# A change to a kernel

A Trainium2 kernel in raw Bass. Each change is traced through the code before it is run; then its result is given, and at the end why.

## The inputs

From the reference program:

~~~python
D_MODEL = 1024
BATCH = 1
SEQ = 256
DEPTH = 2
D_FF = 2816
FFN_RESID = 0.5
EPS = 1e-6
GM_WIDTH = 512
GM_GROUPS = 4
GM_GROUP_DIM = GM_WIDTH // GM_GROUPS
GM_CHUNK = 128
MLA_HEADS = 8
MLA_Q_RANK = 384
MLA_KV_RANK = 256
MLA_NOPE = 64
MLA_ROPE = 32
MLA_QK_DIM = MLA_NOPE + MLA_ROPE
MLA_V = 64
MLA_WIDTH = MLA_HEADS * MLA_V
ROPE_THETA = 10000.0
Q_BLOCK = 128
SSD_HEADS = 8
SSD_HEAD_DIM = 64
SSD_INNER = SSD_HEADS * SSD_HEAD_DIM
SSD_GROUPS = 2
SSD_STATE = 128
SSD_CONV = 4
SSD_CHUNK = 128
SSD_CONV_DIM = SSD_INNER + 2 * SSD_GROUPS * SSD_STATE
N_BRANCH = 3
BRANCH_WIDTH = 512
IN_WIDTHS = (2 * GM_WIDTH, MLA_Q_RANK, MLA_KV_RANK, MLA_ROPE, SSD_INNER, SSD_CONV_DIM, SSD_HEADS, N_BRANCH * D_MODEL)
IN_COLS = sum(IN_WIDTHS)
IN_OFFSETS = tuple(int(v) for v in np.cumsum(IN_WIDTHS)[:-1])
GRID_W = 64
CTX_LEN = 256
N_MIXERS = 4
MIX_RET, MIX_NAT, MIX_POOL, MIX_SWA = 0, 1, 2, 3
N_RET = len(range(MIX_RET, DEPTH, N_MIXERS))
NEG_INF = -1e30
ROPE_BASE = 10000.0
def setup_inputs(seed=0):
    out = dict(first_inputs(seed))
    for name, value in second_inputs(seed + 1).items():
        if name != "x":
            out[name + "_2"] = value
    return out
def setup_inputs(seed=0):
    import zlib
    import numpy as np
    out = dict(_drawn_inputs(seed))
    spreads = {}
    factors = {'gm_v_norm': 7.884,
     'mla_q_norm': 8.0,
     'mla_kv_norm': 6.185,
     'mla_q_gain': 8.0,
     'mla_k_gain': 8.0,
     'ssd_conv_b': 3.112,
     'b_mod_2': 6.347,
     'norm_g_2': 8.0,
     'ret_gn_g_2': 8.0,
     'nat_rpb_2': 64.0,
     'final_norm_g_2': 8.63}
    for name, (base, spread) in spreads.items():
        noise = np.random.default_rng([zlib.crc32(name.encode()), seed]).standard_normal(out[name].shape)
        drawn = base * np.exp(spread * noise) if base else spread * noise
        out[name] = jnp.asarray(drawn.astype(out[name].dtype))
    for name, factor in factors.items():
        out[name] = (out[name] * factor).astype(out[name].dtype)
    return out
~~~

## The kernel

This version passes the check below. Parts that the changes do not touch are left out, as marked.

~~~python
from contextlib import ExitStack
import concourse.bass as bass
from concourse import mybir
F32 = mybir.dt.float32
F32R = mybir.dt.float32r
I32 = mybir.dt.int32
ALU = mybir.AluOpType
ACT = mybir.ActivationFunctionType
AX = mybir.AxisListType.X
P = 128
D = 1024
KD = D // P
SEQ = 256
DEPTH = 2
DFF = 2816
KF = DFF // P
GROUPS = DFF // 256
# ... lines 18 to 21 left out
NEG = -1e30
# ... lines 23 to 29 stand in the diff
PART = SLAB // 2
# ... lines 31 to 50 left out
KINDS = {
    "pe": {"projected": "xbc dtp zp uvp cqp ckvp gp bp qp kvp wop rqp rkp rvp rgp rwp nqp nkp nvp nwp",
           "turned": "turn ty xst bt wst qkt cols modtp", "scores": "sc rap", "probs_turned": "ptp nptp", "neighbour_scores": "nsp",
# ... lines 54 to 65 stand in the diff
        for kind, stages in kinds.items() for stage in stages.split()}
class Ledger:
    def __init__(self, nc, ctx, known):
# ... lines 69 to 75 stand in the diff
        return self.sems[name]
# ... lines 77 to 90 left out
    def inc(self, stage, *key, also=(), frees=None):
        name = f"{self.name}_{KIND.get((self.name, stage), stage)}"
        n = self.l.count[name] = self.l.count.get(name, 0) + 1
        for event in ((stage, *key), *also):
            self.l.events[event] = (name, n)
        if frees is not None:
            self.l.freed[frees] = (name, n)
        return self.l.sem(name), 1
    def at(self, *event):
        return self.l.value(event)
class Slabs:
    def __init__(self):
        self.items, self.index, self.parts, self.part_index = [], {}, [], {}
    def add(self, key, src, kt, n, by_columns=False):
# ... lines 105 to 116 left out
        self.halves, self.loads, self.steps, self.sums, self.rows, self.turns, self.columns = [], {}, {}, {}, {}, {}, {}
        for name, parts in MOD_PARTS.items():
# ... lines 119 to 147 left out
        for half in range(2):
# ... lines 149 to 152 left out
        for half in range(2):
            s.add((("cq", l), half), rows(m, 4 * half, 4, CQ, 384), 4, 384)
        for half in range(2):
# ... lines 156 to 164 left out
        def gate(br, n):
            wide(("g", l, br, n), m, GATES + D * br + 512 * n, 512)
        def branch(br, n):
            s.add(("b", l, br, n), rows(w["w_branch"][l, br], 0, 4, 512 * n, 512), 4, 512)
# ... lines 169 to 182 left out
        for half in range(2):
# ... lines 184 to 189 left out
        for i, part in enumerate("qk"):
            s.add(("r" + part, h), rows(m, 0, KD, 1024 * i + 256 * h, 256), KD, 256, by_columns=True)
        for i, part in enumerate("vg"):
# ... lines 193 to 199 left out
    for i, part in enumerate("qk"):
# ... lines 201 to 204 left out
    for half in range(2):
# ... lines 206 to 209 left out
def build(nc, w, consts, out, known):
    slabs = plan(w)
    mods = Modulation(slabs, w)
    with ExitStack() as ctx:
        L = Ledger(nc, ctx, known)
        base = [nc.sbuf_base + 64 & ~63]
        def place(name, shape, dt=F32, off=None):
            size = 4
            for x in shape[1:]:
                size *= x
            size = (size + 63) // 64 * 64
            if off is None:
                off = base[0]
                base[0] += size
            return nc.alloc_sbuf_tensor_at(name, list(shape), dt, offset=off)
# ... lines 225 to 228 left out
        X = place("X", [P, 4, D])
        cols = place("cols", [P, 4, P])
# ... lines 231 to 234 left out
        aff = place("aff", [P, KD, 2])
# ... lines 236 to 239 left out
        bsum = cols[:, 3, 80:96]
# ... lines 241 to 248 stand in the diff
            t = nc.alloc_sbuf_tensor_at(name, list(shape), dt, offset=A0 + off)
            return t
        xn = arena("xn", [P, 4, D], 0)
        junk_v = arena("junk_v", [P, 512], -4 * KB)
        junk_a = arena("junk_a", [P, 512], -2 * KB)
        rowt = arena("rowt", [P, 4, P], 24 * KB)
# ... lines 255 to 260 stand in the diff
        gcol = vgain[:, 0:48]
        grow = vgain[0:48, P:2 * P]
        gb = nc.alloc_sbuf_tensor_at("gb", [P, 2, D], F32, offset=A0 - 16 * KB)
        def barena(name, shape, off, dt=F32):
            return nc.alloc_sbuf_tensor_at(name, list(shape), dt, offset=B0 + off)
        xr = barena("xr", [P, 8, 259], 0)
        cv = barena("cv", [P, 8, 256], 9 * KB)
# ... lines 268 to 271 left out
        st = barena("st", [P, 512], 29 * KB)
# ... lines 273 to 277 left out
        cq = barena("cq", [P, 2, 384], 45 * KB)
        ckv = barena("ckv", [P, 2, 296], 48 * KB)
        wT = barena("wT", [P, 4, P], 51 * KB)
# ... lines 281 to 293 left out
        qkT = [barena(f"qkT{i}", [P, 512], 2 * i * KB) for i in range(3)]
        pr = barena("pr", [P, 2, 384], 51 * KB)
        pT = [barena(f"pT{i}", [P, 384], 37 * KB + 1536 * i) for i in range(2)]
        yb = barena("yb", [P, 2, 512], 75 * KB)
# ... lines 298 to 310 left out
        Y = arena("Y", [P, 4, D], 54 * KB)
# ... lines 312 to 316 left out
        nv = arena("nv", [P, 4, D], 24 * KB)
        nbias = arena("nbias", [P, 16, 6 * 64], 40 * KB)
        npT = [arena(f"npT{i}", [P, 2, 4, 256], (72 + 8 * i) * KB) for i in range(2)]
        gbn = arena("gbn", [P, 1, D], 88 * KB)
        nt = arena("nt", [P, 512], 72 * KB)
        npr = [arena(f"npr{i}", [P, 2, 512], (64 + 4 * i) * KB) for i in range(2)]
        npr += [barena(f"npr{2 + i}", [P, 2, 512], 4 * i * KB) for i in range(2)]
        fg = arena("fg", [P, D], 70 * KB)
        fo = arena("fo", [P, 2, D], 74 * KB)
# ... lines 326 to 337 stand in the diff
            return cols[:, table, row:row + n]
# ... lines 339 to 427 left out
# ... lines 428 to 435 stand in the diff
                    pe.wait_ge(*L.reader_of(L.held[u]))
                L.held[u] = key
                return bank[u]
            def mm3(ps, lh, ll, rh, rl, start, stop):
# ... lines 440 to 450 stand in the diff
                            m = pe.matmul(ps[o:o + 32, :], ones[:, 0:32], macc[c % 2][:, who if who in whos_of(c) else 0, 512 * half:512 * half + 512],
                                          start=True, stop=True, skip_group_check=True)
                    m.then_inc(*e.inc("modp", c))
# ... lines 454 to 460 stand in the diff
            def split_ready(key, part):
                pe.wait_ge(*e.at("hi", key, part))
                pe.wait_ge(*e.at("lo", key, part))
                return part_views(key, part)[1:]
            def feature_major_arriving(key, T, units, xh, xl, norm, ring):
                w = {0: split_ready(key, 0)}
                held = [new(*u, ring=ring) for u in units]
                for k in range(KD):
                    pe.wait_ge(*e.at("xT", norm, k))
                    for mc in range(2):
# ... lines 471 to 477 left out
                        if k == KD - 1:
                            also = [("used", key, mc)]
                            if len(units) == 2 or mc == 1:
# ... lines 481 to 487 stand in the diff
                u = 0
                for mc in range(2):
                    wh, wl = split_ready(key, mc)
                    if T == 512 or mc == 0:
                        ps = new(*units[u], ring=ring)
                    o = 0 if T == 512 else mc * 256
                    for k in range(KD):
                        m = mm3(ps[:, o:o + T], wh[:, k, :], wl[:, k, :], xh[:, k, 0:T], xl[:, k, 0:T],
                                k == 0, k == KD - 1)
                    if T == 512 or mc == 1:
                        m.then_inc(*e.inc(*units[u], also=[("used", key, mc)]))
# ... lines 499 to 505 stand in the diff
                        pe.wait_ge(*e.at("hidden", *hidden(k0)))
                    wh, wl = split_ready(key, part)
                    kt, n = wh.shape[1], wh.shape[2]
                    last = k0 + kt == total
                    for t in tiles:
                        if ps[t] is None:
                            ps[t] = new(*name, t, ring=ring)
                        for k in range(kt):
                            if norm and t == tiles[0]:
                                pe.wait_ge(*e.at("xT", norm, k0 + k))
                            m = mm3(ps[t][:, 0:n], xh[:, k0 + k, t * P:(t + 1) * P], xl[:, k0 + k, t * P:(t + 1) * P],
                                    wh[:, k, :], wl[:, k, :], k0 + k == 0, k0 + k == total - 1)
                        if last:
                            m.then_inc(*e.inc(*name, t, also=[("used", key, part)] if t == tiles[-1] else []))
                    if not last:
# ... lines 521 to 527 stand in the diff
# ... lines 528 to 530 left out
                    for key in keys:
                        for part in range(slabs.items[slabs.index[key]][4]):
# ... lines 533 to 540 left out
                            used = [("used", key, part)] if t == tiles[-1] else []
                            if k == total:
# ... lines 543 to 549 stand in the diff
                for key in keys[:len(keys) - by_tile]:
                    k0 = rows_by(key, name, ps, xh, xl, k0, total, norm=norm, ring=ring)
                if by_tile:
                    rows_by_tile(keys[len(keys) - by_tile:], name, ps, xh, xl, k0, total, ring, ahead_of_tile)
            def turn_in(name, T, ready):
# ... lines 555 to 559 left out
                for tiles in groups:
# ... lines 561 to 574 stand in the diff
                    for j in range(per):
                        if u * per + j >= chunks:
                            break
                        c = u * per + j
                        for t in tiles_of(T):
                            pe.wait_ge(*e.at(*ready, t))
                            m = pe.transpose(ps[:, j * T + t * P:j * T + (t + 1) * P],
                                             src[:, t, c * P:(c + 1) * P], ident)
                    m.then_inc(*e.inc("ty", name, u))
            def gate_row(l):
                pe.wait_ge(*e.at("gcol", l))
                ps = new("growp", l)
                m = pe.transpose(ps[0:48, 0:P], gcol, ident)
# ... lines 588 to 614 stand in the diff
# ... lines 615 to 618 left out
# ... lines 619 to 628 stand in the diff
                    ps = gate_banks(br, n)
# ... lines 630 to 655 stand in the diff
                    m.then_inc(*e.inc("yd", l, c))
                def head_turned(h):
# ... lines 658 to 664 stand in the diff
                                             qk[:, t, 8 * i + h, :], ident)
                    m.then_inc(*e.inc("qkt", l, h))
                def attention(i):
                    if -1 <= i < HEADS - 1:
                        head_turned(i + 1)
# ... lines 670 to 698 stand in the diff
                        turn_y(("cq", l), cq, 3, 256, ("cqn", l))
# ... lines 700 to 757 left out
                branch(0, 1, ytT[1])
# ... lines 759 to 765 stand in the diff
                m.then_inc(*e.inc("yo", l))
                gate(1, 1, 2)
# ... lines 768 to 776 stand in the diff
                gate_part(2, 1, g21, 3)
                pe.wait_ge(*e.at("yT", ("c", l), 3))
                branch(2, 0, ytT[0])
# ... lines 780 to 786 stand in the diff
# ... lines 787 to 789 left out
                        m.then_inc(*e.inc("ty", ("m", l), u))
                merged_turned(0)
                branch(2, 1, ytT[0])
# ... lines 793 to 799 stand in the diff
                pe.wait_ge(*e.at("yT", ("m", l), 3))
                rows_by((("wo", l, 0), 1), ("wop", l, 0), wo[0], *xT[256], 4, 8)
                rows_by_tile([(("wo", l, 1), 1)], ("wop", l, 1), wo[1], *xT[256], 4, 8)
# ... lines 803 to 871 left out
            for j in range(4):
# ... lines 873 to 884 stand in the diff
                                      nk[64 * s:64 * s + 64, p, 256 * half:256 * half + 256], start=True, stop=True)
                        if half:
                            m.then_inc(*e.inc("nsp", i, s))
# ... lines 888 to 894 stand in the diff
            def pair_attended(p):
                if p == 0:
                    pe.wait_ge(*e.at("nv", 1, 3))
# ... lines 898 to 904 stand in the diff
                                      npT[p % 2][:, s, j, :], start=j == 0, stop=j == 3, skip_group_check=True)
# ... lines 906 to 912 stand in the diff
                    pair_scores(i)
                if 3 <= i < 19:
# ... lines 915 to 924 stand in the diff
            rows_by((("nw", 1), 0), ("nwp", 1), nw[1], *xT[256], 2, 8, (1,))
            pe.wait_ge(*e.at("yn", 7))
            rows_by((("nw", 0), 1), ("nwp", 0), nw[0], *xT[256], 4, 8)
            rows_by_tile([(("nw", 1), 1)], ("nwp", 1), nw[1], *xT[256], 4, 8)
# ... lines 929 to 938 left out
        def ahead(until, key):
            parts = slabs.items[idx[key]][4]
            until(slabs.part_index[key, parts - 1] + NSPLIT - 1)
# ... lines 942 to 949 left out
        def _(act):
# ... lines 951 to 1024 left out
            def mod_rows(name, at):
                if (name, at) in mods.rows:
# ... lines 1027 to 1031 left out
                    act.wait_ge(*e.at("modp", c))
# ... lines 1033 to 1041 stand in the diff
                        if (g * (T // 256) + i) >= 2:
                            g2, i2 = divmod(g * (T // 256) + i - 2, T // 256)
                            act.wait_ge(*e.at("hidden", name, g2, i2))
                        A(sg[:, b, :], unit("gate", name, g, i)[:, :], ACT.Silu).then_inc(*e.inc("sg", name, g, i, frees=("gate", name, g, i)))
                    mod_rows(name, 2 * g)
# ... lines 1047 to 1059 stand in the diff
                        act.wait_ge(*e.at("growp", l))
                        A(grow, unit("growp", l)[0:48, 0:P], ACT.Copy).then_inc(*e.inc("grow", l, frees=("growp", l)))
# ... lines 1062 to 1168 left out
                def gate(br, n, step):
                    for part in range(4):
                        attention(step + part, (("g", l, br, n), part // 2), part % 2)
# ... lines 1172 to 1382 left out
        def _(dve):
# ... lines 1384 to 1523 left out
            def gate_columns(l):
                dve.wait_ge(*e.at("modc", PARTS * l + 8))
                for j in range(3):
                    for who in range(2):
# ... lines 1528 to 1533 stand in the diff
                    ahead(until, (name, "gate", g))
# ... lines 1535 to 1542 stand in the diff
                        dve.wait_ge(*e.at("up", name, g, i))
                        TT(sg[:, b, :], sg[:, b, :], unit("up", name, g, i)[:, :], ALU.mult).then_inc(*e.inc("ht", name, g, i, frees=("up", name, g, i)))
                    if T == 512 and name in MOD_PARTS and g == 7:
                        dve.wait_ge(*e.at("modp", MOD_PARTS[name][-1]))
                    for i in range(per):
                        b = (g * per + i) % 2
# ... lines 1549 to 1555 stand in the diff
                def rows(t, n=1):
                    dve.wait_ge(*e.at("down", name, n, t))
# ... lines 1558 to 1583 left out
                V.tensor_copy(cols[:, i, 0:ROWS[i]], unit("cols", i)[:, 0:ROWS[i]])\
# ... lines 1585 to 1753 left out
                    V.tensor_copy(csc, unit("csp", l, c)[:, 0:16]).then_inc(*e.inc("csc", l, c, frees=("csp", l, c)))
# ... lines 1755 to 1827 left out
                def gate(br, n, step, between=lambda part: None):
                    for part in range(4):
                        attention(step + part, (("g", l, br, n), part // 2), part % 2)
                        between(part)
# ... lines 1832 to 2081 left out
                        m = V.tensor_reduce(small[:, o + s:o + s + 1], unit("nsp", i, s)[:, 256:512], AX, ALU.max)
# ... lines 2083 to 2131 left out
            dve.wait_ge(L.sem("fg_landed"), 16)
# ... lines 2133 to 2137 left out
        def _(pool):
            e = Signals(L, "pool")
            minus_half = bsum[:, 8:9]
# ... lines 2141 to 2146 stand in the diff
                    nc.gpsimd.tensor_tensor(small[:, 8 + t:9 + t], small[:, t:t + 1], minus_half, ALU.pow)\
# ... lines 2148 to 2164 left out
            def gate(name, dst, l, j, whos, free):
                pool.wait_ge(*e.at(*free))
                pool.wait_ge(L.sem("gate_rows_written"), 16 * (l + 1))
                for who in range(whos):
                    pool.dma_start(dst[:, who, :], wide_row(gate_rows[l, j, who], D)).then_inc(L.sem("gate_landed"), 16)
                gates_read[0] += 16 * whos
                L.events[("gb", name)] = ("gate_landed", gates_read[0])
# ... lines 2172 to 2174 left out
            small_loads()
# ... lines 2176 to 2181 stand in the diff
                if l:
                    pool.wait_ge(*e.at("gvn", l - 1, 1))
                pool.wait_ge(*e.at("modtp", MOD_PARTS["f1", l][-1]))
# ... lines 2185 to 2196 left out
                rstd(("qk", l, 1), small[:, 240:256], small[:, 224:240], 16)
# ... lines 2198 to 2208 stand in the diff
            pool.dma_start(rcst[:, :], consts["rcst"]).then_inc(L.sem("rcst_landed"), 16)
# ... lines 2210 to 2215 left out
            def three_heads(t, n):
                y, x = stripe(Y, n, t), stripe(X, n, t)
                pool.wait_ge(*e.at("Y", 2, n, t))
                nc.gpsimd.tensor_tensor(y, y, stripe(gbm, n, t // 2), ALU.mult).then_inc(*e.inc("Yg", 2, n, t))
                pool.wait_ge(*e.at("Yg", 2, n, t))
                nc.gpsimd.tensor_tensor(x, x, y, ALU.add).then_inc(*e.inc("X3", "r", t, n))
            pool.wait_ge(*e.at("gb", ("r",)))
            for n in range(2):
# ... lines 2224 to 2231 stand in the diff
            rpb = w["nat_rpb_2"]
            after = [("nqp", 3), ("nkp", 1, 1), ("nkp", 3, 1), ("nvp", 0, 3)]
            for q4 in range(4):
# ... lines 2235 to 2243 left out
                bv = nbias[:, 4 * q4:4 * q4 + 4, :].rearrange("p h (a c) -> p (h a) c", c=64)
# ... lines 2245 to 2251 stand in the diff
_INS = ["x", "positions", "ffn1_norm", "ffn1_w_in", "ffn1_w_out", "mix_norm", "w_in", "gm_v_norm", "gm_w_s", "gm_b_s",
# ... lines 2253 to 2267 left out
    first = np.clip(c - 8, 0, 48)
# ... lines 2269 to 2303 left out
~~~

## The check

Each version is built for the chip and then run in the instruction-level simulator with its race detector on. The run must end, and the outputs must be finite and agree with the reference within bounds. A version can fail by a data race, a semaphore race, a deadlock, NaN or inf, wrong values, a read of memory that it has not written, or a refusal by the build. The simulator fills memory that was never written with NaN and refuses most reads of bytes that still belong to an earlier tile.

## Change 1, to the kernel above

~~~diff
--- before.py
+++ after.py
@@ -23,7 +23,10 @@
 UV, CQ, CKV, ZC, XBC, DT, GATES = 0, 1024, 1408, 1696, 2208, 3232, 3240
 BANKS = 8
 SHORT, LONG = (0, 1, 2, 3), (4, 5, 6, 7)
+PAIRS, DOWNS, TURNS, MODS, PARAMS = (0, 1, 2, 3, 4, 5), (2, 3, 4, 5), (0, 1, 2, 3, 6, 7, 4, 5), (6, 7), (6, 7, 4)
 ALL, TURNED, VALUES = tuple(range(8)), (4, 5), (6, 7)
+RINGS = {"all": ALL, "short": SHORT, "long": LONG, "turned": TURNED, "values": VALUES, "pairs": PAIRS, "downs": DOWNS,
+         "turns": TURNS, "mods": MODS, "params": PARAMS}
 NRAW = 3
 NSPLIT = 4
 SLAB = 2048
@@ -54,12 +57,12 @@
            "attended": "op nop rop", "scan_sums": "csb csp cbp spp", "scan_out": "yd stp yo"},
     "act": {"projection_kept": "xr z uv cq ckv xs btok q kv rqc rkc rv rg Y0 nq nk nv gate_rows",
             "columns_hi": "xv xh yh qkT pT rah", "gate_row": "grow", "parameters": "sincos lge alog scc_half scc", "mod_rows": "modrow",
-            "probs": "pr npr", "probs_kept": "npT", "attended_hi": "yna", "scan": "cv dte expE expc st wexp", "squares": "ssa xn qkq"},
+            "lows_kept": "glow ulow", "probs": "pr npr", "probs_kept": "npT", "attended_hi": "yna", "scan": "cv dte expE expc st wexp", "squares": "ssa xn qkq"},
     "dve": {"parameters": "cols_copied angles lgx lg ctx_ready modc", "columns_hi": "xhv", "columns_lo": "xT yT ral rvl", "attended_lo": "yn",
             "scan_in": "dtr dtn conv daU csc dec wlog rope", "scan_weights": "diff_half cbm MT xdd ra",
             "scan_rows": "yd_in yo_in yc gvn cqn ckn ya qkr rn ry",
             "merged": "merged mtmp", "attention_max": "nmax nnm", "probs_scaled": "nps", "attended": "yb_head",
-            "residual": "X X3 sgg nt Y Yg", "mean_square": "ms", "gate_cols": "gcol", "norm_cols": "aff wT"},
+            "residual": "X X3 sgg nt Y Yg", "mean_square": "ms", "gate_cols": "gcol", "norm_cols": "aff wT", "sums_kept": "gsum usum"},
     "pool": {"rstd": "rstd", "three_heads": "Yg X3", "padding": "xr0", "keys_rope": "kpe", "bias": "nbias"},
 }
 KIND = {(engine, stage): kind for engine, kinds in KINDS.items()
@@ -69,7 +72,7 @@
         self.nc, self.ctx, self.known = nc, ctx, known
         self.events, self.count, self.sems = {}, {}, {}
         self.bank_of, self.freed, self.params = {}, {}, 16
-        self.held, self.units = {}, {ring: 0 for ring in (ALL, SHORT, LONG, TURNED, VALUES)}
+        self.held, self.units = {}, dict.fromkeys(RINGS, 0)
     def sem(self, name):
         if name not in self.sems:
             self.sems[name] = self.ctx.enter_context(self.nc.semaphore(name))
@@ -241,8 +244,9 @@
         gate_rows = nc.dram_tensor("gate_rows", [DEPTH, 3, 2, D], F32, kind="Internal").ap()
         R0 = base[0]
         KB = 1024
-        xT = {512: (place("xTh", [P, KD, 512], F32R), place("xTl", [P, KD, 512], F32R)),
-              256: (place("xTh256", [P, KD, 256], F32R, off=R0), place("xTl256", [P, KD, 256], F32R, off=R0 + 8 * KB))}
+        xT = {512: (place("xTh", [P, KD, 512], F32R), place("xTl", [P, KD, 512], F32R))}
+        xT256 = place("xT256", [P, KD, 2, 256], F32R, off=R0)
+        xT[256] = xT256[:, :, 0, :], xT256[:, :, 1, :]
         A0 = base[0]
         B0 = A0 - 16 * KB
         def arena(name, shape, off, dt=F32):
@@ -255,6 +259,8 @@
         hh = arena("hh", [P, KF * 512], 0, F32R)
         hl = arena("hl", [P, KF * 512], 44 * KB, F32R)
         sg = arena("sg", [P, 2, 512], 88 * KB)
+        us = arena("us", [P, 2, 512], 66 * KB)
+        glow, ulow = arena("glow", [P, 512], 70 * KB), arena("ulow", [P, 512], 22 * KB)
         mraw = [arena(f"mraw{i}", [P, 2, D], (28 + 8 * i) * KB) for i in range(2)]
         macc = [arena(f"macc{i}", [P, 2, D], (72 + 8 * i) * KB) for i in range(2)]
         modrow = vgain
@@ -326,12 +332,17 @@
         ident = cst[:, C_IDENT:C_IDENT + P]
         upper = cst[:, C_U:C_U + P]
         ones = cst[:, C_ONES:C_ONES + P]
-        bank = [ctx.enter_context(nc.psum_tensor(f"bank{i}", [P, 512], F32)) for i in range(BANKS)]
+        banks = ctx.enter_context(nc.psum_tensor("bank", [P, BANKS, 512], F32))
+        bank = [banks[:, i, :] for i in range(BANKS)]
         mod_landed = [ctx.enter_context(nc.semaphore(f"mod{i}_landed")) for i in range(2)]
         landed = [ctx.enter_context(nc.semaphore(f"raw{i}_landed")) for i in range(NRAW)]
         block = ctx.enter_context(nc.Block())
         def unit(*key):
             return bank[L.known.bank_of[key]] if L.known else bank[0]
+        def halves_of(*key):
+            u = L.known.bank_of[(*key, 0)] if L.known else 0
+            both = banks[:, u:u + 2, :].rearrange("p m (a t) -> p m a t", a=2)
+            return both[:, :, 0, :], both[:, :, 1, :]
         def rY(h):
             return rY3 if h == 3 else (rYh, rYl)
         def col(table, row, n=1):
@@ -428,8 +439,8 @@
         @block.tensor
         def _(pe):
             e = Signals(L, "pe")
-            def new(*key, ring=ALL):
-                u = ring[L.units[ring] % len(ring)]
+            def new(*key, ring="all"):
+                u = RINGS[ring][L.units[ring] % len(RINGS[ring])]
                 L.units[ring] += 1
                 L.bank_of[key] = u
                 if u in L.held:
@@ -440,11 +451,12 @@
                 pe.matmul(ps, lh, rh, start=start, stop=False, skip_group_check=True)
                 pe.matmul(ps, lh, rl, start=False, stop=False, skip_group_check=True)
                 return pe.matmul(ps, ll, rh, start=False, stop=stop, skip_group_check=True)
-            def mod_sums(name, at):
+            def mod_sums(name, at, T):
+                ring = "mods" if T == 256 else "all"
                 if (name, at) in mods.sums:
                     c = mods.sums[name, at]
                     pe.wait_ge(*e.at("mod_step", c, KD - 1))
-                    ps = new("modp", c)
+                    ps = new("modp", c, ring=ring)
                     for half in range(2):
                         for who in range(2):
                             o = 64 * half + 32 * who
@@ -454,7 +466,7 @@
                 if (name, at) in mods.turns:
                     c = mods.turns[name, at]
                     pe.wait_ge(*e.at("modrow", c))
-                    ps = new("modtp", c)
+                    ps = new("modtp", c, ring=ring)
                     for j in range(4):
                         m = pe.transpose(ps[:, j * P:(j + 1) * P], modrow[:, j * P:(j + 1) * P], ident)
                     m.then_inc(*e.inc("modtp", c))
@@ -481,7 +493,28 @@
                                 m.then_inc(*e.inc(*units[mc % len(units)], also=also))
                             else:
                                 m.then_inc(*e.inc(*also[0]))
-            def feature_major(key, T, units, xh, xl, norm=None, ring=ALL):
+            def mm2(ps, k, wh, wl):
+                x = xT256[:, k, :, :].rearrange("p a t -> p (a t)")
+                pe.matmul(ps[:, :], wh[:, k, :], x, start=k == 0, stop=False, skip_group_check=True)
+                return pe.matmul(ps[:, 256:512], wl[:, k, :], xT256[:, k, 0, :], start=False, stop=k == KD - 1,
+                                 skip_group_check=True)
+            def feature_pairs(key, u, norm=None):
+                w, ps = {}, {}
+                order = [(mc, k) for mc in range(2) for k in range(KD)]
+                if norm:
+                    order = [(0, 0), (0, 1), (1, 0), (1, 1)] + [(mc, k) for k in range(2, KD) for mc in range(2)]
+                for mc, k in order:
+                    if norm and mc == 0:
+                        pe.wait_ge(*e.at("xT", norm, k))
+                    if mc not in w:
+                        w[mc] = split_ready(key, mc)
+                        ps[mc] = new(*u, mc, ring="pairs")
+                    m = mm2(ps[mc], k, *w[mc])
+                    if k == KD - 1 and mc == 0:
+                        m.then_inc(*e.inc("used", key, mc))
+                    elif k == KD - 1:
+                        m.then_inc(*e.inc(*u, also=[("used", key, mc)]))
+            def feature_major(key, T, units, xh, xl, norm=None, ring="all"):
                 if norm:
                     feature_major_arriving(key, T, units, xh, xl, norm, ring)
                     return
@@ -499,7 +532,7 @@
                         u += 1
                     else:
                         m.then_inc(*e.inc("used", key, mc))
-            def rows_by(key, name, ps, xh, xl, k0, total, parts=None, hidden=None, norm=None, ring=ALL):
+            def rows_by(key, name, ps, xh, xl, k0, total, parts=None, hidden=None, norm=None, ring="all"):
                 tiles = sorted(ps)
                 for part in parts or range(slabs.items[slabs.index[key]][4]):
                     if hidden:
@@ -521,7 +554,7 @@
                         m.then_inc(*e.inc("used", key, part))
                     k0 += kt
                 return k0
-            def rows_by_tile(keys, name, ps, xh, xl, k0, total, ring=ALL, ahead_of_tile=lambda t: None):
+            def rows_by_tile(keys, name, ps, xh, xl, k0, total, ring="all", ahead_of_tile=lambda t: None):
                 tiles = sorted(ps)
                 for t in tiles:
                     ahead_of_tile(t)
@@ -543,7 +576,7 @@
                                 m.then_inc(*e.inc(*name, t, also=used))
                             elif used:
                                 m.then_inc(*e.inc("used", key, part))
-            def token_major(keys, name, tiles, xh, xl, by_tile=0, ring=ALL, norm=None, ahead_of_tile=lambda t: None):
+            def token_major(keys, name, tiles, xh, xl, by_tile=0, ring="all", norm=None, ahead_of_tile=lambda t: None):
                 ps = dict.fromkeys(tiles)
                 total = sum(slabs.items[slabs.index[k]][2] for k in keys)
                 k0 = 0
@@ -561,14 +594,14 @@
                     for half in range(2):
                         ks = range(4 * half, 4 * half + 4)
                         if len(ps) < KD:
-                            ps += [new("turn", name, k) for k in ks]
+                            ps += [new("turn", name, k, ring="turns" if T == 256 or name == ("g1", 0) else "all") for k in ks]
                         for t in tiles:
                             pe.wait_ge(*e.at(*ready, t, half))
                             for k in ks:
                                 m = pe.transpose(ps[k][:, t * P:(t + 1) * P], xn[:, t, k * P:(k + 1) * P], ident)
                                 if t == order[-1]:
                                     m.then_inc(*e.inc("turn", name, k))
-            def turn_y(name, src, chunks, T, ready, ring=ALL):
+            def turn_y(name, src, chunks, T, ready, ring="all"):
                 per = 512 // T
                 for u in range((chunks + per - 1) // per):
                     ps = new("ty", name, u, ring=ring)
@@ -588,27 +621,34 @@
                 m.then_inc(*e.inc("growp", l))
             def ffn(name, T):
                 turn_in(name, T, ("xn", name))
+                L.units["pairs"] = 0
+                if name == ("g1", 0):
+                    L.units["all"] = 0
                 for g in range(GROUPS):
                     for half, part in enumerate(("gate", "up")):
                         if g == 9 and half == 1 and name in GATES_OF:
                             gate_row(GATES_OF[name])
-                        feature_major((name, part, g), T, [(part, name, g, i) for i in range(T // 256)], *xT[T],
-                                      norm=name if g + half == 0 else None)
+                        first = name if g + half == 0 else None
+                        if T == 256:
+                            feature_pairs((name, part, g), (part, name, g), first)
+                        else:
+                            feature_major((name, part, g), T, [(part, name, g, i) for i in range(2)], *xT[T], norm=first)
                         if name == ("f1", 0) and g + half == 0:
                             turn_parameters()
-                        mod_sums(name, 2 * g + half)
+                        mod_sums(name, 2 * g + half, T)
                 hv = (hh[:, 0:KF * T].rearrange("p (k t) -> p k t", t=T),
                       hl[:, 0:KF * T].rearrange("p (k t) -> p k t", t=T))
+                ring = "downs" if T == 256 else "all"
                 for n in range(2):
                     ps = dict.fromkeys(tiles_of(T))
                     k0 = 0
                     for d in range(6 if n == 0 else 4):
                         k0 = rows_by((name, "down", n, d), ("down", name, n), ps, *hv, k0, KF,
-                                     hidden=(lambda k: (name, k // 2, T // 256 - 1)) if n == 0 else None)
-                        mod_sums(name, 22 + 6 * n + d)
-                rows_by_tile([(name, "down", 1, d) for d in (4, 5)], ("down", name, 1), ps, *hv, k0, KF)
+                                     hidden=(lambda k: (name, k // 2, T // 256 - 1)) if n == 0 else None, ring=ring)
+                        mod_sums(name, 22 + 6 * n + d, T)
+                rows_by_tile([(name, "down", 1, d) for d in (4, 5)], ("down", name, 1), ps, *hv, k0, KF, ring=ring)
             def turn_rows(i):
-                ps = new("cols", i)
+                ps = new("cols", i, ring="params" if i else "all")
                 m = pe.transpose(ps[:, 0:ROWS[i]], rowt[0:ROWS[i], i, :], ident[0:ROWS[i], 0:ROWS[i]])
                 m.then_inc(*e.inc("cols", i))
             def turn_parameters():
@@ -619,10 +659,10 @@
             turn_rows(0)
             def mixers(l):
                 nm = ("mx", l)
-                def project(name, units, norm=None):
-                    token_major([((name, l), 0), ((name, l), 1)], units, range(2), *xT[256], norm=norm)
+                def project(name, units, norm=None, ring="all"):
+                    token_major([((name, l), 0), ((name, l), 1)], units, range(2), *xT[256], norm=norm, ring=ring)
                 def gate_banks(br, n):
-                    return {t: new("gp", l, br, n, t, ring=LONG if br else ALL) for t in range(2)}
+                    return {t: new("gp", l, br, n, t, ring="long" if br else "all") for t in range(2)}
                 def gate_part(br, n, ps, part):
                     rows_by((("g", l, br, n), part // 2), ("gp", l, br, n), ps, *xT[256], 2 * part, 8, (part % 2,))
                 def gate(br, n, step=-6):
@@ -630,26 +670,26 @@
                     for part in range(4):
                         gate_part(br, n, ps, part)
                         attention(step + part)
-                def branch(br, n, yT, ring=SHORT):
+                def branch(br, n, yT, ring="short"):
                     token_major([("b", l, br, n)], ("bp", l, br, n), range(2), *yT, ring=ring)
                 def scan_sums(c):
                     pe.wait_ge(*e.at("daU", l, c))
                     for h2 in range(2):
-                        ps = new("csb", l, c, h2, ring=VALUES if c else ALL)
+                        ps = new("csb", l, c, h2, ring="values" if c else "all")
                         m = pe.matmul(ps[:, :], ones, E_[:, 4 * h2:4 * h2 + 4, :], start=True, stop=True)
                         m.then_inc(*e.inc("csb", l, c, h2))
-                    ps = new("csp", l, c, ring=TURNED if c else ALL)
+                    ps = new("csp", l, c, ring="turned" if c else "all")
                     m = pe.matmul(ps[:, 0:8], upper, small[:, 32 + 8 * c:40 + 8 * c], start=True, stop=True)
                     m = pe.matmul(ps[:, 8:16], ones, small[:, 32 + 8 * c:40 + 8 * c], start=True, stop=True)
                     m.then_inc(*e.inc("csp", l, c))
-                    ps = new("cbp", l, c, ring=TURNED if c else ALL)
+                    ps = new("cbp", l, c, ring="turned" if c else "all")
                     for g in range(2):
                         m = pe.matmul(ps[:, g * P:(g + 1) * P], cv[:, 4 + g, c * P:(c + 1) * P],
                                       cv[:, 6 + g, c * P:(c + 1) * P], start=True, stop=True)
                     m.then_inc(*e.inc("cbp", l, c))
                 def scan_inside(c):
                     pe.wait_ge(*e.at("MT", l, c))
-                    ps = new("yd", l, c, ring=SHORT if c else ALL)
+                    ps = new("yd", l, c, ring="short" if c else "all")
                     for h in range(8):
                         m = pe.matmul(ps[:, h * 64:(h + 1) * 64], E_[:, h, :], xdt[:, h * 64:(h + 1) * 64],
                                       start=True, stop=True)
@@ -658,7 +698,7 @@
                     if h == 0:
                         for t in range(2):
                             pe.wait_ge(*e.at("qkr", l, t))
-                    ps = new("qkt", l, h, ring=SHORT)
+                    ps = new("qkt", l, h, ring="short")
                     for i in range(2):
                         for t in range(2):
                             m = pe.transpose(ps[0:QK, 256 * i + t * P:256 * i + (t + 1) * P],
@@ -670,29 +710,31 @@
                     if 0 <= i < HEADS:
                         h = i
                         pe.wait_ge(*e.at("qkT", l, h))
-                        ps, a = new("sc", l, h, ring=SHORT), qkT[h % 3]
+                        ps, a = new("sc", l, h, ring="short"), qkT[h % 3]
                         m = pe.matmul(ps[:, 0:P], a[0:QK, 0:P], a[0:QK, 256:384], start=True, stop=True)
                         m = pe.matmul(ps[:, 256:512], a[0:QK, P:256], a[0:QK, 256:512], start=True, stop=True)
                         m.then_inc(*e.inc("sc", l, h))
                     if 1 <= i <= HEADS:
                         h = i - 1
                         pe.wait_ge(*e.at("pr", l, h))
-                        ps = new("ptp", l, h, ring=SHORT)
+                        ps = new("ptp", l, h, ring="short")
                         for j in range(3):
                             m = pe.transpose(ps[:, j * P:(j + 1) * P], pr[:, h % 2, j * P:(j + 1) * P], ident)
                         m.then_inc(*e.inc("ptp", l, h))
                     if 2 <= i < HEADS + 2:
                         h = i - 2
                         pe.wait_ge(*e.at("pT", l, h))
-                        ps, a = new("op", l, h, ring=SHORT), pT[h % 2]
+                        ps, a = new("op", l, h, ring="short"), pT[h % 2]
                         v0, v1 = (vv[:, t, h, :] for t in range(2))
                         m = pe.matmul(ps[:, 0:64], a[:, 0:P], v0, start=True, stop=True)
                         m = pe.matmul(ps[:, 64:128], a[:, P:2 * P], v0, start=True, stop=False)
                         m = pe.matmul(ps[:, 64:128], a[:, 2 * P:3 * P], v1, start=False, stop=True)
                         m.then_inc(*e.inc("op", l, h))
                 turn_in(nm, 256, ("xn", nm))
-                project("cq", ("cqp", l), nm)
-                project("ckv", ("ckvp", l))
+                L.units["pairs"] = 0
+                project("cq", ("cqp", l), nm, ring="pairs")
+                project("ckv", ("ckvp", l), ring="pairs")
+                L.units["all"] = 4
                 for i in range(4):
                     feature_major(("xbc", l, i), 256, [("xbc", l, i)], *xT[256])
                     if i == 1:
@@ -759,7 +801,7 @@
                 gate(1, 0, -2)
                 scan_inside(1)
                 pe.wait_ge(*e.at("st", l))
-                ps = new("yo", l, ring=SHORT)
+                ps = new("yo", l, ring="short")
                 for g in range(2):
                     m = pe.matmul(ps[:, g * 256:(g + 1) * 256], cv[:, 6 + g, P:2 * P],
                                   st[:, g * 256:(g + 1) * 256], start=True, stop=True)
@@ -768,9 +810,9 @@
                 gate(2, 0, 6)
                 g21 = gate_banks(2, 1)
                 gate_part(2, 1, g21, 0)
-                turn_y(("b", l), yb, 4, 256, ("yb", l), SHORT)
+                turn_y(("b", l), yb, 4, 256, ("yb", l), "short")
                 gate_part(2, 1, g21, 1)
-                turn_y(("c", l), z, 4, 256, ("yc", l), SHORT)
+                turn_y(("c", l), z, 4, 256, ("yc", l), "short")
                 pe.wait_ge(*e.at("yT", ("b", l), 1))
                 branch(1, 0, ytT[1])
                 gate_part(2, 1, g21, 2)
@@ -780,7 +822,7 @@
                 branch(1, 1, ytT[1])
                 def merged_turned(n):
                     for u in range(2 * n, 2 * n + 2):
-                        ps = new("ty", ("m", l), u, ring=LONG)
+                        ps = new("ty", ("m", l), u, ring="long")
                         for j in range(2):
                             for t in range(2):
                                 pe.wait_ge(*e.at("mg", l, n, t))
@@ -793,7 +835,7 @@
                 pe.wait_ge(*e.at("yT", ("m", l), 1))
                 wo = {}
                 for n in range(2):
-                    wo[n] = {t: new("wop", l, n, t, ring=SHORT) for t in range(2)}
+                    wo[n] = {t: new("wop", l, n, t, ring="short") for t in range(2)}
                     rows_by((("wo", l, n), 0), ("wop", l, n), wo[n], *xT[256], 0, 8)
                     if n == 0:
                         merged_turned(1)
@@ -873,12 +915,12 @@
                 feature_major(("nq", j), 256, [("nqp", j)], *xT[512], norm=("n",) if j == 0 else None)
             for j in range(4):
                 feature_major(("nk", j), 512, [("nkp", j, i) for i in range(2)], *xT[512])
-            token_major([(("nv", 0), 0), (("nv", 0), 1)], ("nvp", 0), range(4), *xT[512], ring=LONG)
+            token_major([(("nv", 0), 0), (("nv", 0), 1)], ("nvp", 0), range(4), *xT[512], ring="long")
             pe.wait_ge(*e.at("nq", 3))
             pe.wait_ge(*e.at("nk", 3, 1))
             def pair_scores(i):
                 p, t = divmod(i, 2)
-                ps = [new("nsp", i, s, ring=SHORT) for s in range(2)]
+                ps = [new("nsp", i, s, ring="short") for s in range(2)]
                 for half in range(2):
                     for s in range(2):
                         m = pe.matmul(ps[s][:, 256 * half:256 * half + 256], nq[64 * s:64 * s + 64, p, t * P:(t + 1) * P],
@@ -888,7 +930,7 @@
             def pair_turned(i):
                 for s in range(2):
                     pe.wait_ge(*e.at("nps", i, s))
-                    ps = new("nptp", i, s, ring=TURNED)
+                    ps = new("nptp", i, s, ring="turned")
                     for j in range(4):
                         m = pe.transpose(ps[:, j * P:(j + 1) * P], npr[i % 4][:, s, j * P:(j + 1) * P], ident)
                     m.then_inc(*e.inc("nptp", i, s))
@@ -898,7 +940,7 @@
                 for t in range(2):
                     for s in range(2):
                         pe.wait_ge(*e.at("npT", 2 * p + t, s))
-                ps = new("nop", p, ring=VALUES)
+                ps = new("nop", p, ring="values")
                 for j in range(4):
                     for s in range(2):
                         m = pe.matmul(ps[64 * s:64 * s + 64, 0:256], nv[:, j, (2 * p + s) * 64:(2 * p + s) * 64 + 64],
@@ -906,7 +948,7 @@
                 m.then_inc(*e.inc("nop", p))
             for i in range(2):
                 pair_scores(i)
-            token_major([(("nv", 1), 0), (("nv", 1), 1)], ("nvp", 1), range(4), *xT[512], ring=LONG)
+            token_major([(("nv", 1), 0), (("nv", 1), 1)], ("nvp", 1), range(4), *xT[512], ring="long")
             nw = {}
             for i in range(2, 20):
                 if i < 16:
@@ -915,10 +957,10 @@
                     pair_turned(i - 3)
                 if i == 17:
                     pe.wait_ge(*e.at("yn", 3))
-                    nw[0] = {t: new("nwp", 0, t, ring=SHORT) for t in range(2)}
+                    nw[0] = {t: new("nwp", 0, t, ring="short") for t in range(2)}
                     rows_by((("nw", 0), 0), ("nwp", 0), nw[0], *xT[256], 0, 8)
                 if i == 18:
-                    nw[1] = {t: new("nwp", 1, t, ring=SHORT) for t in range(2)}
+                    nw[1] = {t: new("nwp", 1, t, ring="short") for t in range(2)}
                     rows_by((("nw", 1), 0), ("nwp", 1), nw[1], *xT[256], 0, 8, (0,))
                 if i >= 5 and i % 2:
                     pair_attended((i - 5) // 2)
@@ -1033,9 +1075,20 @@
                     if c:
                         act.wait_ge(*e.at("modtp", c - 1))
                     A(modrow[:, :], unit("modp", c)[:, :], ACT.Copy).then_inc(*e.inc("modrow", c, frees=("modp", c)))
+            def low_half(dst, part, name, g, stage, summed):
+                act.wait_ge(*e.at(part, name, g))
+                if g:
+                    act.wait_ge(*e.at(summed, name, g - 1))
+                A(dst.rearrange("p (m t) -> p m t", m=2), halves_of(part, name, g)[1], ACT.Copy).then_inc(*e.inc(stage, name, g))
+                L.freed[(part, name, g, 1)] = L.events[(stage, name, g)]
             def ffn(name, T, nxt):
                 for g in range(GROUPS):
-                    for i in range(T // 256):
+                    if T == 256:
+                        ahead(until, (name, "gate", g))
+                        low_half(glow, "gate", name, g, "glow", "gsum")
+                        act.wait_ge(*e.at("gsum", name, g))
+                        A(sg[:, g % 2, :], sg[:, g % 2, :], ACT.Silu).then_inc(*e.inc("sg", name, g, 0))
+                    for i in range(T // 256 if T == 512 else 0):
                         ahead(until, (name, "gate", g))
                         act.wait_ge(*e.at("gate", name, g, i))
                         b = (g * (T // 256) + i) % 2
@@ -1047,13 +1100,15 @@
                     if name == ("f1", 0):
                         parameters(g)
                     ahead(until, (name, "up", g))
+                    if T == 256:
+                        low_half(ulow, "up", name, g, "ulow", "usum")
                     for i in range(T // 256):
                         b = (g * (T // 256) + i) % 2
                         o = (g * (T // 256) + i) * 512
                         act.wait_ge(*e.at("ht", name, g, i))
                         if T == 512 and name in MOD_PARTS and g == 7 and i == 0:
                             act.wait_ge(*e.at("mod_step", MOD_PARTS[name][-1], KD - 1))
-                        A(hh[:, o:o + 512], sg[:, b, :], ACT.Copy).then_inc(*e.inc("hhi", name, g, i))
+                        A(hh[:, o:o + 512], (sg if T == 512 else us)[:, b, :], ACT.Copy).then_inc(*e.inc("hhi", name, g, i))
                     mod_rows(name, 2 * g + 1)
                     if g == 9 and name in GATES_OF:
                         l = GATES_OF[name]
@@ -1528,6 +1583,13 @@
                         m = TS(gcol[:, 16 * j + 8 * who:16 * j + 8 * who + 8],
                                modc[:, l, (j * 3 + 2) * 8:(j * 3 + 3) * 8, who], 1.0 if j == 1 else 0.5, None, ALU.mult)
                 m.then_inc(*e.inc("gcol", l))
+            def summed(dst, low, part, name, g, kept, stage):
+                dve.wait_ge(*e.at(kept, name, g))
+                if stage == "usum" and g >= 2:
+                    dve.wait_ge(*e.at("hidden", name, g - 2, 0))
+                TT(dst.rearrange("p (m t) -> p m t", m=2), halves_of(part, name, g)[0],
+                   low.rearrange("p (m t) -> p m t", m=2), ALU.add).then_inc(*e.inc(stage, name, g))
+                L.freed[(part, name, g, 0)] = L.events[(stage, name, g)]
             def ffn(name, T, l=0, j=0, whos=(), nxt=None):
                 per = T // 256
                 for g in range(GROUPS):
@@ -1535,8 +1597,15 @@
                     if name == ("f1", 0):
                         parameters(g)
                     mod_steps(name, 2 * g)
+                    if T == 256:
+                        summed(sg[:, g % 2, :], glow, "gate", name, g, "glow", "gsum")
                     ahead(until, (name, "up", g))
-                    for i in range(per):
+                    if T == 256:
+                        summed(us[:, g % 2, :], ulow, "up", name, g, "ulow", "usum")
+                        dve.wait_ge(*e.at("usum", name, g))
+                        dve.wait_ge(*e.at("sg", name, g, 0))
+                        TT(us[:, g % 2, :], us[:, g % 2, :], sg[:, g % 2, :], ALU.mult).then_inc(*e.inc("ht", name, g, 0))
+                    for i in range(per if T == 512 else 0):
                         b = (g * per + i) % 2
                         o = (g * per + i) * 512
                         dve.wait_ge(*e.at("sg", name, g, i))
@@ -1549,7 +1618,8 @@
                         o = (g * per + i) * 512
                         dve.wait_ge(*e.at("ht", name, g, i))
                         dve.wait_ge(*e.at("hhi", name, g, i))
-                        TT(hl[:, o:o + 512], sg[:, b, :], hh[:, o:o + 512].bitcast(F32), ALU.subtract).then_inc(*e.inc("hidden", name, g, i))
+                        TT(hl[:, o:o + 512], (sg if T == 512 else us)[:, b, :], hh[:, o:o + 512].bitcast(F32), ALU.subtract)\
+                            .then_inc(*e.inc("hidden", name, g, i))
                     mod_steps(name, 2 * g + 1)
                     if g == 8 and name in GATES_OF:
                         gate_columns(GATES_OF[name])
@@ -2141,6 +2211,11 @@
             def rstd(name, dst, src, n):
                 pool.wait_ge(*e.at("ms", name))
                 nc.gpsimd.tensor_tensor(dst, src, minus_half.to_broadcast([P, n]), ALU.pow).then_inc(*e.inc("rstd", name))
+            def mod_steps(name, at):
+                pass
+            def products(name):
+                for at in range(34):
+                    mod_steps(name, at)
             def norm(name, T):
                 for t in tile_order(name, T):
                     pool.wait_ge(*e.at("ms", name, t))
@@ -2176,6 +2251,7 @@
             for l in range(DEPTH):
                 if l:
                     norm(("f1", l), 256)
+                products(("f1", l))
                 norm(("mx", l), 256)
                 pool.wait_ge(*e.at("turn", ("mx", l), KD - 1))
                 nc.gpsimd.memset(xr[:, :, 0:3], 0.0).then_inc(*e.inc("xr0", l))
@@ -2198,11 +2274,16 @@
                 for c in range(2):
                     rstd(("yc", l, c), small[:, 218:220], small[:, 216:218], 2)
                 norm(("f2", l), 256)
+                products(("f2", l))
+            def steps(name):
+                for at in range(34):
+                    mod_steps(name, at)
             def gate_rows_out(l):
                 pool.wait_ge(*e.at("grow", l))
                 pool.dma_start(gate_rows[l].rearrange("j w (k p) -> (j w k) p", p=P), grow[:, :])\
                     .then_inc(L.sem("gate_rows_written"), 16)
             norm(("g1", 0), 512)
+            steps(("g1", 0))
             gate_rows_out(0)
             gate(("g1", 0), gb, 0, 0, 2, ("up", ("g1", 0), GROUPS - 1, 1))
             norm(("r",), 512)
@@ -2224,8 +2305,10 @@
                 for t in range(4):
                     three_heads(t, n)
             norm(("g2", 0), 512)
+            steps(("g2", 0))
             gate(("g2", 0), gb, 0, 2, 2, ("up", ("g2", 0), GROUPS - 1, 1))
             norm(("g1", 1), 512)
+            steps(("g1", 1))
             gate_rows_out(1)
             gate(("g1", 1), gb, 1, 0, 2, ("up", ("g1", 1), GROUPS - 1, 1))
             norm(("n",), 512)
@@ -2245,7 +2328,8 @@
                 nc.gpsimd.tensor_tensor(bv, bv, mask, ALU.add).then_inc(*e.inc("nbias", q4))
             gate(("n",), gbn, 1, 1, 1, ("nvp", 0, 3))
             norm(("g2", 1), 256)
-            gate(("g2", 1), gb, 1, 2, 1, ("up", ("g2", 1), GROUPS - 1, 0))
+            products(("g2", 1))
+            gate(("g2", 1), gb, 1, 2, 1, ("up", ("g2", 1), GROUPS - 1))
             pool.dma_start(fg[:, :], wide_row(w["final_norm_g_2"], D)).then_inc(L.sem("fg_landed"), 16)
             norm(("last",), 256)
     return L
~~~

### Trace

1. Hunks in order.
 - Ring tuples and `RINGS`; `self.units = dict.fromkeys(RINGS, 0)`.
 - `KINDS` gains `lows_kept` (ACT) and `sums_kept` (DVE) semaphores.
 - `xT[256]` becomes two views of one `xT256` tile at `R0`.
 - New arena tiles `us` (66 KB), `glow` (70 KB), `ulow` (22 KB).
 - One PSUM tensor `banks`, with views `bank[i]`, and `halves_of`.
 - PE: named rings; `mod_sums` takes T; `mm2` and `feature_pairs`; ring choices in turns, downs, params, cq and ckv.
 - ACT: `low_half`, and `ffn` with T=256 uses it.
 - DVE: `summed`, and `ffn` with T=256 uses it.
 - Pool: empty `mod_steps`, `products`, `steps`; the last gate call waits on `("up", ("g2", 1), GROUPS - 1)`.

2. `xT256` is 8*2*256*4 = 16 KB at `R0`. The old pair took 8 KB + 8 KB from `R0`. `B0 = A0 - 16 * KB` is `R0 + 16 KB`, because the 512 pair takes 32 KB. The footprint is the same.

3. Does `mm2` compute the three products? With `wh` it streams 512 columns `[xh | xl]`, so columns 0:256 hold wh·xh and 256:512 hold wh·xl. The second matmul adds wl·xh to 256:512. At k=0 only the first has `start=True`. The Trainium skill's PSUM page says that clears bits over the whole bank, then the write sets them; the second, without start, then adds. For k=1 to 7 both add. The sum of the halves is the old `mm3` result. The view `"p a t -> p (a t)"` merges contiguous dims, and 512 fp32 is one bank.

4. Banks for T=256. `L.units["pairs"] = 0`, two banks per unit in a ring of six: gate0 takes 0,1; up0 takes 2,3; gate1 takes 4,5; up1 takes 0,1. The pairs are adjacent, so `banks[:, u:u + 2, :]` is right. Group 10: gate10 is unit 20, banks 4,5; up10 is unit 21, banks 0,1.

5. Could a bank be refilled while a half is still read? ACT's `low_half` frees key `(...,1)` at its own event, yet DVE's `summed` reads both banks afterwards. The first bank of the pair is freed by `gsum` or `usum`, and `new(*u, mc, ring="pairs")` takes mc=0 first, so PE has waited on DVE before it reaches the odd bank. For downs (2,3,4,5) the count moves by 4 per ffn, so bank 2 (usum 9) comes before 3, and 4 (gsum 10) before 5. For turns, 0 comes before 1. The odd banks are covered by queue order on PE. ACT and DVE do not collide in a bank: `dve.wait_ge(*e.at(kept, name, g))` puts DVE after ACT within a unit. The other unit in flight has other banks.

6. Operands of `summed`: one PSUM input and one SBUF input, output in SBUF, fp32. The skill's PSUM page allows one PSUM tensor input to VectorE. ACT reads PSUM and writes SBUF fp32. Legal.

7. Buffer reuse within the ffn. `glow`: ACT waits `gsum` of g-1 before rewriting. `ulow`: likewise with `usum`. `us[:, g % 2]`: DVE waits `hidden` of g-2, which itself waited on `hhi` of g-2, the ACT reader. `sg[:, g % 2]`: its previous reader was the DVE multiply `ht` of g-2; DVE waited on `ht` of g-2 before the subtract. First trip g=0: `glow(0)` waits only on `gate(0)`, the matmul output.

8. Space beside neighbours. For T=256 `hh` is 22*256*4 = 22 KB, spanning 0 to 22 KB, and `hl` spans 44 to 66 KB. `ulow` is 22 to 24 KB, `us` 66 to 70 KB, `glow` 70 to 72 KB. `mraw` spans 28 to 44 KB, `macc` 72 to 88 KB, `sg` 88 to 92 KB. No overlap among those. `npr0` and `npr1` (64 to 72 KB) were read by PE transposes before `gate(0)` of g2, so that use is ordered by PE. `vgain`'s offset is in left-out lines.

9. One more tile starts at 70 KB: `fg = arena("fg", [P, D], 70 * KB)`, 4 KB, spanning 70 to 74 KB. `glow` is its lower half. Its writer is `pool.dma_start(fg[:, :], wide_row(w["final_norm_g_2"], D))`, straight after `gate(("g2", 1), gb, 1, 2, 1, ("up", ("g2", 1), GROUPS - 1))`. Is that DMA ordered after the last use of `glow`, in group 10 of ("g2", 1)?

10. On Pool, `gate` waits on the `up` event of group 10, on `gate_rows_written`, and issues a DMA into `gb` without waiting for it. Then comes the `fg` DMA. `products(("g2", 1))` is a loop of `pass`. So the only recent wait is PE's `up(10)`.

11. What does PE `up(10)` imply? Bank waits: unit 21 reuses banks 0,1 of unit 18, which is gate9, so `gsum(9)` and `glow(9)` are done. Weight waits: `split_ready` wants hi and lo of up10. ACT's and DVE's `ahead(until, (name, "gate", g))` reaches the gate's last part plus `NSPLIT - 1` = 3; up10 has 8*256/1024 = 2 parts, so its splits are queued before `low_half(glow, ...)` on ACT and before `summed(sg..., glow, ...)` on DVE. So nothing PE waited on follows `glow(10)` or `gsum(10)`.

12. `glow(10)` is an ACT write into 70 to 72 KB, waiting on `gate(10)` and `gsum(9)`. `gsum(10)` is a DVE read of it. Neither precedes `up(10)` by any semaphore, and neither waits for `fg_landed`: the printed wait `dve.wait_ge(L.sem("fg_landed"), 16)` stands in the later output code. So the DMA write of `fg` is unordered against both. Before the change 70 to 74 KB lay above `hl` (66 KB) and below `sg` (88 KB), and `macc` (from 72 KB) is not used in ("g2", 1), so the same early DMA touched nothing live.

13. Other removed events: T=256 `gate` and `up` lost their `i` index, and the printed consumer in Pool was updated; T=512 consumers keep theirs. Each wait in `low_half`, `summed` and the multiply has a producer that does not depend on it, so no cycle appears.

14. Weighing: arithmetic, banks and in-loop buffers hold. The overlap of `fg` and `glow` is unordered on every schedule; ACT and DVE would usually finish while up10's matmuls run, so values may be right, but a race detector working from order should report it. Forecast: a data race between the `fg` DMA and the last `glow` write and read.

Verdict before the run: it fails with a data race (chance of passing: 8 in 100).

### Result

The version failed with a data race.

~~~text
RaceCondition: Single-core race (core 0)
WRITE(fg_159) without proper synchronization with prior op READ(glow_83) which is DVE instruction #2733, but this WRITE is only synchronized with DVE instructions through #2731. The current op is SDMA packets on SWDGE queue 0 (qPoolDynamic) engines 0,1,2,3,4,5,6,7,8,9,10,11,12,13,14,15 (#62 on engine 0).
Prior Instruction I-30029 : DVE TensorTensor wait:S[act_lows_kept]>=109 out=[dt.float32@sg_81_set:[[1024, 128], [1, 512]]] in=[dt.float32@bank_set+2048:[[4096, 128], [512, 2], [1, 256]], dt.float32@glow_83_set:[[512, 128], [1, 512]]] op=AluOpType.add  update:S[dve_sums_kept]++1
Current Instruction I-30389 :  PL DMACopy out=[dt.float32@fg_159_set:[[1024, 128], [1, 1024]]] in=[dt.float32@in_final_norm_g_2_dram_set:[[0, 128], [1, 1024]]] queue=qPoolDynamic mode=Copy oob_is_err=True cce_op=AluOpType.bypass single_packet=False ant_dge_precooked=False  update:S[fg_landed]+=16
~~~

## Trying a fix

Steps 9 to 12 already found it: `fg_159` is written while DVE #2733, `gsum` of group 10 of `("g2", 1)`, reads `glow_83`. Its `act_lows_kept` value 109 fits: four earlier T=256 ffns give 88, then 21 counts. Pool is ordered only through #2731.

~~~diff
--- before.py
+++ after.py
@@ -2331,4 +2331,5 @@
             products(("g2", 1))
             gate(("g2", 1), gb, 1, 2, 1, ("up", ("g2", 1), GROUPS - 1))
+            pool.wait_ge(*e.at("gsum", ("g2", 1), GROUPS - 1))
             pool.dma_start(fg[:, :], wide_row(w["final_norm_g_2"], D)).then_inc(L.sem("fg_landed"), 16)
             norm(("last",), 256)
~~~

The new wait puts the `fg` DMA after the last read of `glow`, and `gsum` itself waits for ACT's write, so both accesses are covered. No cycle appears: `gsum` needs `glow`, which needs only `gate` and the previous `gsum`. The later `usum` increment comes from DVE after the counted one, so the wait is not racy. A pass is likely; the remaining risk is a hidden fault in the last down projection or output. Chance of passing: 86 in 100.

The patched version passed the check.

The run confirms that the wait for `gsum` of group 10 closes the reported race; the patched version was not run on a chip. It cures the fault and keeps the whole change, giving up only the early start of the `fg` load. The forecast says `glow` "needs only `gate` and the previous `gsum`"; on ACT it also follows `ahead(until, (name, "gate", g))` and the work queued before it. The pass shows no deadlock from that.

## Why change 1 failed

In the kernel before the change, no tile shown in use by this pass lay at 70 to 74 KB, so the wait on `up` was enough for the same early DMA.

A chip has no ordering here either. If ACT or DVE lags, the sum reads `fg` bytes or `glow` overwrites `fg`; how often that would happen was not measured.

The trace in hindsight. Steps 9 to 12 decided it and hold: the shared 70 KB offset, the single wait on `up`, and the finding that group 10's `gsum` precedes nothing PE waited on. Recounts agree: unit 20 lies on banks 4 and 5, matching `bank_set+2048` in the message (4 * 512 elements), and unit 21 on banks 0 and 1, last held by gate9. Step 11 rested partly on the left-out `until` for how far the splits run ahead; the message's #2731 against #2733 settles that the wait falls short. Step 8 left `vgain`'s offset open, and the patched version shows no fault from it. The ACT write named in step 12 is not in the message; the same added wait covers it, since `summed` waits for `glow` first. No second fault showed.

To carry over. When a change places a new scratch tile at a fixed offset, list every tile overlapping those bytes, including ones loaded early by DMA for the next phase. Check that the DMA is ordered after the scratch tile's last use, read or write, directly or through a chain of waits; an event of another engine from the same group is enough only if it follows that use.
